# A change to a kernel

A Trainium2 kernel in Tile. Each change is traced through the code before it is run; then its result is given, and at the end why.

## The inputs

From the reference program:

~~~python
D_MODEL = 1024
BATCH = 1
SEQ = 512
DEPTH = 2
N_MIXERS = 2
D_FF = ((8 * D_MODEL // 3 + 127) // 128) * 128
HALF_STEP = 0.5
RMS_EPS = 1e-6
MASK_VALUE = -1e30
NSA_HEAD_DIM = 64
NSA_HEADS = D_MODEL // NSA_HEAD_DIM
NSA_KV_HEADS = NSA_HEADS // 4
NSA_GROUP = NSA_HEADS // NSA_KV_HEADS
CMP_BLOCK = 32
CMP_STRIDE = 16
CMP_HIDDEN = NSA_HEAD_DIM
SEL_BLOCK = 64
N_SELECT = 16
WINDOW = 512
Q_BLOCK = 32
FORCED_SCORE = 1e4
NSA_IN = NSA_HEADS * NSA_HEAD_DIM + 6 * NSA_KV_HEADS * NSA_HEAD_DIM + 3 * NSA_HEADS
RWKV_HEAD_DIM = 64
RWKV_HEADS = D_MODEL // RWKV_HEAD_DIM
DECAY_LORA = max(32, int(round(1.8 * D_MODEL ** 0.5 / 32)) * 32)
AAA_LORA = max(32, int(round(1.8 * D_MODEL ** 0.5 / 32)) * 32)
GATE_LORA = max(32, int(round(0.6 * D_MODEL ** 0.8 / 32)) * 32)
GN_EPS = 64e-5
RWKV_IN = 3 * D_MODEL + DECAY_LORA + AAA_LORA + GATE_LORA
kernel_name = 'hybrid_nsa_rwkv7_macaron_sandwich'
_first_inputs = setup_inputs
_narrow_inputs = setup_inputs
~~~

The reference program's inputs, by name, type and shape:

~~~text
x: float32 [1, 512, 1024]
ffn1_norm_pre: float32 [2, 1024]
ffn1_w_gu: float32 [2, 1024, 5632]
ffn1_w_down: float32 [2, 2816, 1024]
ffn1_norm_post: float32 [2, 1024]
mix_norm_pre: float32 [2, 1024]
nsa_w_in: float32 [1, 1024, 2608]
nsa_pe_k: float32 [1, 32, 64]
nsa_w_ck1: float32 [1, 32, 64, 64]
nsa_w_ck2: float32 [1, 64, 64]
nsa_pe_v: float32 [1, 32, 64]
nsa_w_cv1: float32 [1, 32, 64, 64]
nsa_w_cv2: float32 [1, 64, 64]
nsa_w_out: float32 [1, 1024, 1024]
rwkv_mu: float32 [1, 6, 1024]
rwkv_w_in: float32 [1, 1024, 3360]
rwkv_w0: float32 [1, 1024]
rwkv_w_w2: float32 [1, 64, 1024]
rwkv_a0: float32 [1, 1024]
rwkv_w_a2: float32 [1, 64, 1024]
rwkv_w_g2: float32 [1, 160, 1024]
rwkv_k_k: float32 [1, 1024]
rwkv_k_a: float32 [1, 1024]
rwkv_r_k: float32 [1, 16, 64]
rwkv_gn_w: float32 [1, 1024]
rwkv_gn_b: float32 [1, 1024]
rwkv_w_out: float32 [1, 1024, 1024]
mix_norm_post: float32 [2, 1024]
ffn2_norm_pre: float32 [2, 1024]
ffn2_w_gu: float32 [2, 1024, 5632]
ffn2_w_down: float32 [2, 2816, 1024]
ffn2_norm_post: float32 [2, 1024]
~~~

## The kernel

This version passes the check below. Parts that the changes do not touch are left out, as marked.

~~~python
import math
from itertools import chain
from contextlib import ExitStack
import numpy as np
import concourse.bass as bass
import concourse.tile as tile
from concourse import mybir
from concourse.masks import make_identity
F32 = mybir.dt.float32
F32R = mybir.dt.float32r
AF = mybir.ActivationFunctionType
OP = mybir.AluOpType
AX = mybir.AxisListType
PSUM = bass.MemoryType.PSUM
P = 128
S = 512
D = 1024
KT = D // P
FF = 2816
FT = FF // P
NB = S // P
CH = 1024
TAIL = 3
NRAW = 3
NW = 4
# ... lines 26 to 29 left out
C = 64
GN_EPS = 64e-5
# ... lines 32 to 40 left out
NSP = 9
NSQ = 5
NPT = 6
def weave(first, *others, every=1):
    for i, _ in enumerate(first):
        for g in others:
            if i % every == 0:
                next(g, None)
class Fill:
    def __init__(self, *gs):
        self.all = (i for g in gs for i in g)
# ... lines 52 to 56 left out
class Net:
    def __init__(self, ctx, tc, io):
        self.tc, self.nc, self.io = tc, tc.nc, io
        nc = self.nc
        self.const = ctx.enter_context(tc.tile_pool(name="const", bufs=1))
        self.act = ctx.enter_context(tc.tile_pool(name="act", bufs=1))
        self.ps = ctx.enter_context(tc.tile_pool(name="ps", bufs=4, space=PSUM))
        dram = ctx.enter_context(tc.tile_pool(name="park", bufs=1, space=bass.MemoryType.DRAM))
        self.hpark = dram.tile([S, D], F32, name="hpark")
        self.dram = dram
        self.ident = self.const.tile([P, P], F32, name="ident")
        self.mhalf = self.const.tile([P, 16], F32, name="mhalf")
        nc.vector.memset(self.mhalf, -0.5)
        self.wpool = ctx.enter_context(tc.tile_pool(name="wpool", bufs=1))
        self.chunk = 0
        self.stack = []
        self.turn = {}
        self.kinds = KINDS
        self.pins = {}
        self.first = []
    def cst(self, name):
        c0, n, rows = CONST[name]
# ... lines 79 to 83 left out
    def pop(self, n=1):
        for _ in range(n):
            self.stack.pop().__exit__(None, None, None)
# ... lines 87 to 104 left out
        self.slots = self.push("slots")
    def bank(self, kind="bank"):
        k = self.kinds[kind]
        i = self.turn.get(kind, 0)
        self.turn[kind] = i + 1
        tag = f"p{k[i % len(k)]}"
        return self.ps.tile([P, 512], F32, tag=tag, name=tag, bufs=1)
    def slot(self, dtype=F32, shape=(P, S)):
        return self.slots.tile(list(shape), dtype, tag="slot", name="slot", bufs=self.nslots)
    def small(self, shape, name, bufs=4, dtype=F32):
        return self.work.tile(list(shape), dtype, tag=name, name=name, bufs=bufs)
# ... lines 116 to 133 stand in the diff
            (eng or nc.vector).tensor_sub(lo, raw, hi.bitcast(F32))
        return raw, hi, lo
    def ahead(self, c0):
        c, self.chunk = self.chunk, c0
        for _ in range(4):
            raw = self.raw_weights()
            hi, lo = [[self.slot(F32R) for _ in range(2)] for _ in range(2)]
            for i in range(2):
                self.split(raw[:, S * i:S * i + S], hi[i], lo[i])
            self.first.append((raw, hi, lo))
        self.chunk = c
    def gain(self, name, i, tag):
        g = self.hpool.tile([P, D], F32, tag=tag, name=tag)
        self.nc.sync.dma_start(out=g, in_=self.io[name][i:i + 1, :].to_broadcast([P, D]))
# ... lines 148 to 155 stand in the diff
    def xn(self):
        return self.work.tile([P, D], F32, name="xn", bufs=4)
    def early_pair(self):
        t = self.xn().bitcast(F32R)
        return t[:, 0:S], t[:, S:2 * S]
    def junk(self):
        return self.small([P, 512], "junk", 1)
    def rstd(self, src, half=1.0):
        nc = self.nc
        ss = self.small([P, 2], "ss")
        for q in range(2):
            nc.scalar.activation(self.junk(), src[q], AF.Square, scale=1.0 / (half * math.sqrt(D)),
                                 accum_out=ss[:, q:q + 1])
        r = self.small([P, 2], "rstd")
        nc.vector.tensor_scalar(r[:, 0:1], ss[:, 0:1], ss[:, 1:2], 1e-6 / half ** 2, op0=OP.add, op1=OP.add)
        nc.gpsimd.tensor_tensor(r[:, 1:2], r[:, 0:1], self.mhalf[:, 0:1], op=OP.pow)
        return r[:, 1:2]
    def prenorm(self, b, g, alone=False):
        nc = self.nc
        lo, hi = [slice(q * 512, q * 512 + 512) for q in range(2)]
# ... lines 176 to 184 left out
    def by_feat(self, x, q, kind):
        t = self.bank(kind)
        for j in range(4):
            kt = q * 4 + j
            self.nc.tensor.transpose(t[:, j * P:(j + 1) * P], x[:, kt * P:(kt + 1) * P], self.ident)
        return t.rearrange("p (k c) -> p k c", k=4)
    def to_feat(self, b, x, xh, xl, kind=None):
        for q in range(2):
            tv = self.by_feat(x, q, kind or ("bank", "bank", "sc", "pt")[b])
            ks, tb = slice(q * 4, q * 4 + 4), slice(b * P, b * P + P)
# ... lines 195 to 205 left out
    def to_x(self, name, i, g=None):
        xh = self.act.tile([P, KT, S], F32R, name="xh")
        xl = self.act.tile([P, KT, S], F32R, name="xl")
        g = g or self.gain(name, i, "gpre")
        def after(b, alone=False):
            self.to_feat(b, self.prenorm(b, g, alone), xh, xl)
        return xh, xl, after
    def feat_tile(self, out, xh, xl, w=None, ts=slice(0, S)):
        raw, hi, lo = w or self.weights()
        part = lambda t, k: t[k // 4][:, P * (k % 4):P * (k % 4) + P] if isinstance(t, list) else t[:, P * k:P * k + P]
        for kt in range(KT):
# ... lines 217 to 223 left out
        pb = [self.bank() for _ in range(4)]
        for th in range(2):
# ... lines 226 to 228 left out
    def tok_proj(self, n, src, gpost, half, after, ahead=False):
# ... lines 230 to 292 left out
        sa, sb = self.xn(), self.xn()
        s1, s2, s3, s4 = sa[:, 512:1024], sa[:, 0:512], sb[:, 0:512], sb[:, 512:1024]
        ws = []
        def pair(src, n):
            hi = self.wpool.tile([P, CH], F32R, name="whi", bufs=NW)
# ... lines 298 to 308 left out
        def prod(bank, w, h, x, more=False):
# ... lines 310 to 312 left out
        A, B, E = [self.bank(k) for k in ("sa", "sb", "se")]
        p, q = [self.small([P, S], "sp", NSQ) for _ in range(2)]
        p1, p2, q1, q2 = p[:, 0:H], p[:, H:S], q[:, 0:H], q[:, H:S]
# ... lines 316 to 331 left out
    def ffn(self, xh, xl, gpost, after, ahead=False):
# ... lines 333 to 357 left out
    def nsa(self, xh, xl):
        nc, io = self.nc, self.io
# ... lines 360 to 391 left out
            cw[t] = [self.wpool.tile([P, CH], F32, tag="raw", name="raw", bufs=NRAW).rearrange("p (i c) -> p i c", i=16),
                     loc.tile([P, 16], F32, name=f"cpe{t}"), loc.tile([64, P], F32, name=f"cw2{t}")]
# ... lines 394 to 521 left out
        def turned(g):
            tp = self.bank()
            for b in range(NB):
                nc.tensor.transpose(tp[:, b * P:b * P + P], scs[g][:, b].rearrange("p u n -> p (u n)"), self.ident)
            pcts[g] = scs[g].rearrange("p b u n -> p (b u n)")
            nc.scalar.activation(pcts[g], tp, AF.Copy)
            yield
        def biases(g):
            for u in range(4):
                t = loc.tile([P, S], F32, name="bias", bufs=NBIAS)
# ... lines 532 to 581 left out
        def combine(g):
# ... lines 583 to 594 left out
            for j in range(2):
# ... lines 596 to 602 left out
                for br, dst in ((0, y), (1, o[:, 1, j])):
                    bc = self.bank("sc")
# ... lines 605 to 609 left out
        def steps(*gs):
            for g in gs:
                yield from g
# ... lines 613 to 620 left out
        self.kinds = NSA_KINDS
        bias, sums, ps, os = {}, {}, {}, {}
        fill = Fill(vproj(), gproj(), compressed(0), qproj(2), turned(0), qproj(3), compressed(1), kproj(1, 0), turned(1),
# ... lines 624 to 627 left out
        for r, (g, b, _, brs) in enumerate(rounds):
            ahead, m = iter(()), 0
            if r + 1 < len(rounds):
                f, c, items, _ = rounds[r + 1]
# ... lines 632 to 650 left out
        self.kinds = KINDS
        self.pop(2)
        return opair
    def to_u(self, name, i):
        u = self.act.tile([P, KT, S], F32, tag="xh", name="xh")
        g = self.gain(name, i, "gpre")
        def after(b):
            x = self.prenorm(b, g)
            for q in range(2):
                tv = self.by_feat(x, q, "bank" if b < 2 else ("sc", "pt")[b - 2])
                o = u[:, q * 4:q * 4 + 4, b * P:(b + 1) * P]
                if q or b < 2:
                    self.nc.scalar.activation(o, tv, AF.Copy)
                else:
                    self.nc.vector.tensor_copy(o, tv)
        return u, after
    def rwkv(self, u, layer):
        nc, io = self.nc, self.io
        KAPPA = math.exp(-0.5)
# ... lines 670 to 676 stand in the diff
        vp = self.push("rwkv")
        big = lambda: vp.tile([P, D], F32, tag="big", name="big", bufs=8)
        two = lambda: vp.tile([P, D], F32, tag="two", name="two", bufs=2)
        ab = lambda: vp.tile([P, 4 * D], F32, tag="ab", name="ab", bufs=4)
        tmp = lambda: vp.tile([P, S], F32, name="tmp", bufs=4)
        halves = lambda t: [t.bitcast(F32R)[:, S * i:S * i + S] for i in range(2)]
        self.xn = big
        self.junk = lambda: vp.tile([P, 512], F32, tag="tb", name="junk", bufs=2)
        prm = vp.tile([P, 19 * KT], F32, name="prm")
        nc.sync.dma_start(out=prm[:, 0:12 * KT], in_=io["rwkv_prm"])
        mu = lambda i, kt: prm[:, i * KT + kt:i * KT + kt + 1]
        omu = lambda i, kt: mu(13 + i, kt)
        par = lambda i, j: prm[:, (6 + i) * KT + j:(6 + i) * KT + j + 1]
        W0, A0, KK, KA, RK, GB, OKA = range(7)
        for d, s, n in ((6 + OKA, 6 + KA, 1), (13, 0, 6)):
            nc.vector.tensor_scalar(prm[:, d * KT:(d + n) * KT], prm[:, s * KT:(s + n) * KT], -1.0, 1.0,
# ... lines 693 to 701 stand in the diff
        nc.sync.dma_start(out=ind.rearrange("p k h -> p (k h)"), in_=self.cst("ind"))
        sel = vp.tile([64, CH], F32R, name="sel")
        st = big()
        nc.sync.dma_start(out=st[0:64], in_=self.cst("sel"))
        nc.gpsimd.tensor_copy(sel, st[0:64])
        keep = big()[:, 0:S]
        nc.vector.memset(keep, 1.0)
        nc.vector.memset(keep[:, 0:S:C], 0.0)
        vpark = self.dram.tile([S, D], F32, name="vpark")
        gpark = self.dram.tile([P + 32, S], F32, name="gpark")
# ... lines 712 to 714 left out
        pc = vp.tile([P, KT, NC], F32, name="pc")
        bonx = vp.tile([P, NC, KT, 2], F32, name="bonx")
        v3 = lambda t: t.rearrange("p (c t) -> p c t", t=C)
        turn = [0]
        def either():
            turn[0] += 1
            return nc.vector if turn[0] % 3 else nc.gpsimd
        def mix(i, kt, eng):
            t = big()
            h, l = halves(t)
            x = vp.tile([P, S], F32, tag="tb", name="tb", bufs=2)
            nc.scalar.activation(x, u[:, kt, :], AF.Copy, scale=omu(i, kt))
            nc.vector.scalar_tensor_tensor(x[:, 1:], u[:, kt, 0:S - 1], mu(i, kt), x[:, 1:], op0=OP.mult, op1=OP.add)
            nc.scalar.activation(h, x, AF.Copy)
            eng.tensor_sub(l, x, h.bitcast(F32))
            return h, l
        AB = [[ab().rearrange("p (j c t) -> p j c t", j=4, c=NC) for _ in range(2)] for _ in range(2)]
        sides = lambda j: [t[:, j % 4] for t in AB[j // 4]]
        def decay():
            self.chunk = base
            view = lambda t: t.rearrange("p (k c) -> p k c", k=KT)
            w = view(self.raw_weights())
            wm = [view(self.wpool.tile([P, CH], F32R, name="whi", bufs=NW).bitcast(F32)) for _ in range(2)]
            for r in range(2):
                for i, t in zip((16 + r, 3 + r), wm):
                    m = prm[:, i * KT:(i + 1) * KT].rearrange("p (k o) -> p k o", o=1).to_broadcast([P, KT, 64])
                    nc.vector.tensor_tensor(t[:, :, own[r]], w[:, :, own[r]], m, op=OP.mult)
            pb = self.bank()
            for th in range(2):
                t0 = HS * th
                for kt in range(KT):
                    nc.tensor.matmul(pb[:, t0:t0 + HS], wm[0][:, kt, :], u[:, kt, t0:t0 + HS],
                                     start=kt + th == 0, stop=False, skip_group_check=True)
                t1 = max(t0, 1)
                for kt in range(KT):
                    nc.tensor.matmul(pb[:, t1:t0 + HS], wm[1][:, kt, :], u[:, kt, t1 - 1:t0 + HS - 1],
                                     start=False, stop=th == 1 and kt == KT - 1, skip_group_check=True)
                yield
            xs = halves(big())
            t = tmp()
            nc.scalar.activation(t[0:64], pb[0:64], AF.Tanh)
            for r, src in enumerate((t[0:64], pb[64:128])):
                nc.scalar.activation(xs[r][own[r]], src, AF.Copy)
                nc.vector.tensor_sub(xs[r][own[1 - r]], src, xs[r][own[r]].bitcast(F32))
            self.chunk = base + 3
            w2 = [self.weights() for _ in range(2)]
            for j in range(KT):
                js = slice(j * P, j * P + P)
# ... lines 763 to 781 stand in the diff
            for n, r0, pb in zip((P, 32), (0, P), pbs):
# ... lines 783 to 793 stand in the diff
                em = v3(tmp())
                nc.scalar.activation(em, cum, AF.Exp, scale=kap[:, 0:1])
                nc.scalar.activation(A[:, :, C:], cum, AF.Exp, scale=kap[:, 1:2])
                nc.gpsimd.tensor_mul(A[:, :, 0:C], aa, em)
                nc.vector.tensor_scalar(aa, aa, par(KA, j), par(OKA, j), op0=OP.mult, op1=OP.add)
# ... lines 799 to 811 stand in the diff
                            xs[kt] = mix(i, kt, eng())
                        for n in range(4):
                            ns, ws = slice(P * n, P * n + P), slice(512 * kk + P * n, 512 * kk + P * n + P)
                            if i == 2:
# ... lines 816 to 862 stand in the diff
                    c = HC * th + q % HC
                    for e in range(2):
                        nc.tensor.matmul(gb[own[e], q, :], B[own[e], c, 0:C], A[own[e], c, 0:C], start=True, stop=True)
                gs = vp.tile([P, 2 * HC, C], F32, tag="tb", name="tb", bufs=2)
                nc.vector.tensor_tensor(gs, gb, mask, op=OP.mult)
                nc.sync.dma_start(out=md[th][8 * jp:8 * jp + 8].rearrange("q e s t -> (e s) q t"), in_=gs)
# ... lines 869 to 890 stand in the diff
                    t = vp.tile([P, 256], F32, name="tmpi")[:, 0:n * m].rearrange("p (i k) -> p i k", i=n)
                    nc.gpsimd.tensor_tensor(t, ms[:, j, j + 1:32].rearrange("p (i o) -> p i o", o=1).to_broadcast([P, n, m]),
# ... lines 893 to 911 stand in the diff
                    for i in range(16):
                        for e in range(2):
                            r1, r2 = slice(64 * e, 64 * e + 32), slice(64 * e + 32, 64 * e + 64)
                            q = 16 * h + i
                            if w == 0:
                                nc.tensor.matmul(zv[r2, i, :], mt[r1, i, 32:64], t11[r1, q, :], start=True, stop=True)
                            else:
                                nc.tensor.matmul(zv[r1, i, :], z[r2, q, :], mt[r2, i, 32:64], start=True, stop=True)
                    for e in range(2):
                        r1, r2 = slice(64 * e, 64 * e + 32), slice(64 * e + 32, 64 * e + 64)
                        if w == 0:
# ... lines 923 to 929 stand in the diff
        def bonus():
            bon = self.bank("bon")
            for j in range(KT):
                A, B = sides(j)
                pr = tmp()
                nc.vector.scalar_tensor_tensor(v3(pr), A[:, :, C:], par(RK, j), B[:, :, C:], op0=OP.mult, op1=OP.mult)
                for b in range(NB):
                    nc.tensor.matmul(bon[:, 16 * b + 2 * j:16 * b + 2 * j + 2], pr[:, b * P:b * P + P],
                                     ind[:, j, 2 * j:2 * j + 2], start=True, stop=True)
                yield
            for b in range(NB):
                for r in range(2):
                    nc.vector.tensor_copy(bonx[hi, 2 * b + r].rearrange("p k e -> p (k e)"),
                                          bon[64 * r:64 * r + 64, 16 * b:16 * b + 16])
            yield
        def value(g, b, acc):
            t = tmp()
            if b % 2:
                nc.vector.tensor_copy(t, acc)
# ... lines 949 to 1058 stand in the diff
            raw, wh, wl = self.weights()
            gh, gl = halves(big())
            t = tmp()
            nc.sync.dma_start(out=t, in_=gpark[0:P])
            self.split(t, gh, gl)
            raw = self.raw_weights()
            wr, gr, t = self.wpool.tile([P, CH], F32R, name="whi", bufs=NW), halves(big())[0], tmp()
            for i in range(3):
                nc.sync.dma_start(out=t[32 * i:32 * i + 32], in_=gpark[P:P + 32])
            for x, y, q in ((wr, raw, 2), (gr, t, 1)):
                qs = slice(32 * q, 32 * q + 32)
                nc.scalar.activation(x[0:96], y[0:96], AF.Copy)
                nc.vector.tensor_sub(x[qs], y[qs], x[qs].bitcast(F32))
            terms = ((wh, gh), (wh, gl), (wl, gh), (wr[0:96], gr[0:96]))
            for jp in range(4):
                if jp % 2 == 0:
                    prs = ab().bitcast(F32R).rearrange("p (i w t) -> p i w t", i=4, w=2)
                ys = [tmp() for _ in range(2)]
# ... lines 1077 to 1083 stand in the diff
                        nc.scalar.activation(v3(ys[e][:, HS * th:HS * th + HS]), tv[:, :, e, :], AF.Identity,
                                             bias=par(GB, 2 * jp + e))
                for e in range(2):
                    i = 2 * jp + e
                    gp = self.bank("fin")
                    for n, (w, x) in enumerate(terms):
                        nc.tensor.matmul(gp, w[:, i * P:i * P + P], x, start=n == 0, stop=n == 3)
                    nc.vector.tensor_mul(ys[e], ys[e], gp)
                    pairs[i] = [prs[:, i % 4, w, :] for w in range(2)]
                    self.split(ys[e], *pairs[i])
                yield
# ... lines 1095 to 1112 stand in the diff
            nc.sync.dma_start(out=g, in_=io[nm][layer:layer + 1, :].to_broadcast([P, D]))
            gains.append(g)
        hh = ab().rearrange("p (b d) -> p b d", b=NB)
        self.h = [hh[:, b] for b in range(NB)]
        for b in range(NB):
# ... lines 1118 to 1124 stand in the diff
            w = self.weights()
            for kk in range(2):
                kt = 2 * kp + kk
                for b in range(NB):
                    self.mm3(acc[b], [t[:, b * P:b * P + P] for t in pairs[kt]],
                             [t[:, 512 * kk:512 * kk + 512] for t in w[1:]], kt == 0, kt == KT - 1)
        weave(fin)
        self.chunk = off + 4
        ws = [self.weights() for _ in range(4)]
        xh, xl = [self.act.tile([P, KT, S], F32R, tag=t, name=t) for t in ("xh", "xl")]
        self.turn["fin"] = 0
        for b in range(NB):
            other = self.bank("fin")
            for kt in range(KT):
# ... lines 1139 to 1144 left out
        self.kinds = KINDS
# ... lines 1146 to 1156 left out
def pack_nsa(w_in):
    q = pack_cols(w_in, 0, 8)
    kc, vc, ks, _, kw, _ = [pack_cols(w_in, 1024 + 256 * i, 2) for i in range(6)]
# ... lines 1160 to 1169 left out
def _consts():
# ... lines 1171 to 1186 left out
    ind = (h == 2 * p + (i // 64)[:, :, None]).astype(f)
    parts["ind"] = ind.reshape(P, KT * 32)
    sel = np.zeros((P, KT, P), f)
# ... lines 1190 to 1199 left out
CONST = {}
# ... lines 1201 to 1209 left out
    w2 = np.stack([np.concatenate([w, w]) for w in (w_w2, w_a2)])
# ... lines 1211 to 1222 left out
        xh, xl, after = net.to_x("ffn1_norm_pre", 0, g)
# ... lines 1224 to 1302 left out
    io = {k: nc.dram_tensor(f"in_{k}", v.shape, mybir.dt.from_np(v.dtype), kind="ExternalInput").ap()
          for k, v in arrays.items()}
# ... lines 1305 to 1309 left out
~~~

## The check

Each version is built for the chip and then run in the instruction-level simulator with its race detector on. The run must end, and the outputs must be finite and agree with the reference within bounds. A version can fail by a data race, a semaphore race, a deadlock, NaN or inf, wrong values, a read of memory that it has not written, or a refusal by the build. The simulator fills memory that was never written with NaN and refuses most reads of bytes that still belong to an earlier tile. Tile gives a tile its slot at its first write; tiles of one tag take their slots in the order in which the code first writes them, while other ready work may be reordered; a deadlock over slots is found when the kernel is built. The race detector takes semaphore waits and drains, with what follows from them, as order. Queue order serves between TensorE's matmuls and transposes, except in the row-tile case below; on another engine it does not order a compute instruction's write after an earlier compute instruction's read, whatever the distance. It also counts as data races, when nothing orders them, two engines on one PSUM bank and 32-partition quadrant, reads included; two matmuls from different row tiles of one tiling mode into one bank and quadrant; and two Pool instructions in which different Q7 cores both read or both write the same 16 partitions, the cores being counted from each operand's start partition. A wait on an engine's compute instruction covers its earlier compute instructions. Most reads of SBUF or PSUM bytes last written under another tensor's name are refused, padding included.

## Change 1, to the kernel above

~~~diff
--- before.py
+++ after.py
@@ -116,18 +116,19 @@
     def raw_weights(self, raw=None):
         if raw is None:
             raw = self.wpool.tile([P, CH], F32, name="raw", bufs=NRAW)
-        self.nc.sync.dma_start(out=raw, in_=self.io["wpack"][self.chunk])
+        self.last_raw = self.nc.sync.dma_start(out=raw, in_=self.io["wpack"][self.chunk])
         self.chunk += 1
         return raw
-    def weights(self, eng=None, pins=()):
+    def weights(self, eng=None, pins=(), raw=None):
         nc = self.nc
-        raw = self.raw_weights()
+        if raw is None:
+            raw = self.raw_weights()
         hi = self.wpool.tile([P, CH], F32R, name="whi", bufs=NW)
         lo = self.wpool.tile([P, CH], F32R, name="wlo", bufs=NW)
         with ExitStack() as ctx:
             for a, _ in pins:
                 ctx.enter_context(self.tc.issue_after(a.ins))
-            nc.scalar.activation(hi, raw, AF.Copy)
+            self.last_hi = nc.scalar.activation(hi, raw, AF.Copy)
         with ExitStack() as ctx:
             for _, b in pins:
                 ctx.enter_context(self.tc.issue_after(b.ins))
@@ -148,8 +149,9 @@
         return g
     def mm3(self, out, lhs, rhs, start, stop, more=False):
         for i, (a, b) in enumerate(((0, 0), (0, 1), (1, 0))):
-            self.nc.tensor.matmul(out, lhs[a], rhs[b], start=start and i == 0, stop=stop and i == 2,
-                                  skip_group_check=more)
+            m = self.nc.tensor.matmul(out, lhs[a], rhs[b], start=start and i == 0, stop=stop and i == 2,
+                                      skip_group_check=more)
+        return m
     def split(self, src, hi, lo, eng=None):
         i = self.nc.scalar.activation(hi, src, AF.Copy)
         return i, (eng or self.nc.vector).tensor_sub(lo, src, hi.bitcast(F32))
@@ -670,7 +672,7 @@
         NC, HC, HS = S // C, S // C // 2, S // 2
         base = self.chunk
         self.kinds = {"bank": (0, 1, 2, 3, 4, 5), "low": (3, 4, 5, 6), "ot": (6, 7), "bon": (7,), "iv": (6, 7),
-                      "g": (0, 1, 2, 3), "yb": (4, 5), "sb": (6, 7), "fin": (4, 5, 6, 7)}
+                      "acc": (0, 1, 2, 3), "g": (0, 1), "tr": (2, 3), "y": (4, 5), "d": (6, 7), "fin": (4, 5, 6, 7)}
         self.kinds.update({f"f{b}": (b, 4 + b) for b in range(NB)})
         self.turn = {}
         self.open_work()
@@ -693,9 +695,6 @@
                                     op0=OP.mult, op1=OP.add)
         own = [slice(0, 64), slice(64, 128)]
         lo, hi = own
-        gnw = vp.tile([P, 512], F32, name="gnw")
-        for e in range(2):
-            nc.sync.dma_start(out=gnw[own[e], :], in_=io["rwkv_gnw"][e:e + 1, :].to_broadcast([64, 512]))
         tri = vp.tile([P, 2 * C], F32, name="tri")
         nc.sync.dma_start(out=tri, in_=self.cst("tri"))
         ind = vp.tile([P, KT, 32], F32, name="ind")
@@ -763,19 +762,20 @@
                 pw, pa = [self.bank("low") for _ in range(2)]
                 for r, out in enumerate((pw, pa)):
                     nc.tensor.matmul(out, w2[r][1][:, js], xs[r], start=True, stop=False)
-                    nc.tensor.matmul(out, w2[r][2][own[r], js], xs[r][own[r]], start=False, stop=True)
+                    nc.tensor.matmul(out, w2[r][2][:, js], xs[r], start=False, stop=True)
                 B = sides(j)[1]
                 nc.scalar.activation(cums[j], pw, AF.Sigmoid, bias=par(W0, j))
                 nc.scalar.activation(B[:, :, C:], v3(pa), AF.Sigmoid, bias=par(A0, j))
                 nc.vector.tensor_tensor_scan(cums[j], keep, cums[j], 0.0, OP.mult, OP.add)
                 yield
+        gx, gs = [], []
         def gate():
             self.chunk = base + 1
             part = lambda t, kt, n: t[:, kt * P:kt * P + n]
             ws = [self.weights() for _ in range(2)]
             pbs = [self.bank() for _ in range(2)]
             for kt in range(KT):
-                x = mix(5, kt, nc.gpsimd)
+                x = gx[kt]
                 for n, w, pb in zip((P, 32), ws, pbs):
                     self.mm3(pb[0:n], [part(t, kt, n) for t in w[1:]], x, kt == 0, kt == KT - 1)
                 yield
@@ -783,11 +783,15 @@
                 t = tmp()
                 nc.scalar.activation(t[0:n], pb[0:n], AF.Sigmoid)
                 nc.sync.dma_start(out=gpark[r0:r0 + n], in_=t[0:n])
+                gs.append(t[0:n, S - 1:S])
         def decays():
             kap = self.small([P, 2], "kap", 1)
             last = sides(KT - 1)[1][:, NC - 1, 2 * C - 1:]
             for i, k in enumerate((KAPPA, -KAPPA)):
                 nc.vector.tensor_scalar(kap[:, i:i + 1], last, 0.0, k, op0=OP.mult, op1=OP.add)
+                for g in gs:
+                    n = g.shape[0]
+                    nc.vector.scalar_tensor_tensor(kap[0:n, i:i + 1], g, 0.0, kap[0:n, i:i + 1], op0=OP.mult, op1=OP.add)
             for j in range(KT):
                 A, B = sides(j)
                 cum, aa = v3(cums[j]), B[:, :, C:]
@@ -799,13 +803,19 @@
                 nc.gpsimd.tensor_mul(aa, aa, em)
                 nc.gpsimd.tensor_copy(pc[:, j, :], A[:, :, 2 * C - 1])
                 yield
-        def dense(i, off, evict, eng, other=iter(())):
+        anchor, raws = {}, {}
+        def load(n):
+            if n not in raws:
+                self.chunk = base + n
+                raws[n] = self.raw_weights()
+            return raws.pop(n)
+        def dense(i, off, evict, eng, other=iter(()), done=None):
             xs = {}
             for g in range(2):
                 acc = [self.bank() for _ in range(4)]
                 for kp in range(KT // 2):
-                    self.chunk = base + off + 4 * g + kp
-                    w = self.weights()
+                    w = self.weights(raw=load(off + 4 * g + kp))
+                    anchor["act"], anchor["sp"] = self.last_hi, self.last_raw
                     for kk in range(2):
                         kt = 2 * kp + kk
                         if g == 0:
@@ -816,47 +826,49 @@
                                 lhs, rhs = [t[:, ns] for t in xs[kt]], [t[:, 512 * kk:512 * kk + 512] for t in w[1:]]
                             else:
                                 lhs, rhs = [t[:, ws] for t in w[1:]], xs[kt]
-                            self.mm3(acc[n], lhs, rhs, kt == 0, kt == KT - 1)
+                            anchor["pe"] = self.mm3(acc[n], lhs, rhs, kt == 0, kt == KT - 1)
                         next(other, None)
                         yield
                 for n in range(4):
                     evict(g, n, acc[n])
                     yield
-        n2 = []
+                if done:
+                    yield from done(g)
+        n2 = {}
         def key(g, n, acc):
             j = 4 * g + n
             A, B = sides(j)
-            if j == 0:
-                n2.append(self.bank("bon"))
+            if n == 0:
+                n2[g] = self.bank("bon")
             sq, kk = tmp(), v3(tmp())
             nc.scalar.activation(sq, acc, AF.Square, scale=par(KK, j))
             nc.scalar.activation(kk, v3(acc), AF.Copy, scale=par(KK, j))
             nc.vector.tensor_mul(B[:, :, C:], B[:, :, C:], v3(acc))
-            nc.tensor.matmul(n2[0][0:32, :], ind[:, j, :], sq, start=j == 0, stop=j == KT - 1)
+            nc.tensor.matmul(n2[g][0:32, :], ind[:, j, :], sq, start=n == 0, stop=n == 3)
             nc.gpsimd.tensor_mul(B[:, :, 0:C], kk, A[:, :, 0:C])
             nc.gpsimd.tensor_copy(A[:, :, 0:1], kk[:, :, 0:1])
             nc.vector.tensor_mul(A[:, :, 1:C], kk[:, :, 1:], A[:, :, C:2 * C - 1])
-        rinv = vp.tile([64, S], F32R, name="rinv")
-        def root():
-            t = tmp()[0:32]
-            nc.scalar.activation(t, n2[0][0:32, :], AF.Sqrt)
+        def root(g, ts=slice(0, S)):
+            t = tmp()[0:32, ts]
+            r = rinv[g][:, ts]
+            nc.scalar.activation(t, n2[g][0:32, ts], AF.Sqrt)
             nc.vector.tensor_scalar(t, t, 1e-12, None, op0=OP.max)
             nc.vector.reciprocal(t, t)
-            self.split(t, rinv[0:32], rinv[32:64])
-        def normalise(th):
-            cs = slice(HC * th, HC * th + HC)
-            for j in range(KT):
-                pb = self.bank("ot")[:, 0:HS]
-                nc.tensor.matmul(pb, sel[:, j * P:j * P + P], rinv[:, HS * th:HS * th + HS], start=True, stop=True)
+            self.split(t, r[0:32], r[32:64])
+        def normalise(g, c0, n):
+            cs, ts = slice(c0, c0 + n), slice(c0 * C, (c0 + n) * C)
+            for j in range(4 * g, 4 * g + 4):
+                pb = self.bank("ot")[:, 0:n * C]
+                nc.tensor.matmul(pb, sel[:, j * P:j * P + P], rinv[g][:, ts], start=True, stop=True)
                 A, B = sides(j)
-                nc.vector.tensor_mul(B[:, cs, 0:C], B[:, cs, 0:C], v3(pb))
-                nc.vector.tensor_mul(A[:, cs, 0:C], A[:, cs, 0:C], v3(pb))
+                for t in (B, A):
+                    nc.vector.tensor_mul(t[:, cs, 0:C], t[:, cs, 0:C], v3(pb))
                 yield
-        md = {}
-        def systems(th):
-            md[th] = self.dram.tile([32, 2, C, C], F32, name=f"md{th}")
+        md = [self.dram.tile([32, 2, C, C], F32, name=f"md{th}") for th in range(2)]
+        rinv = [vp.tile([64, S], F32R, name="rinv", bufs=2) for _ in range(2)]
+        def systems(g, th):
             mask = tri[:, 0:C].rearrange("p (o t) -> p o t", o=1).to_broadcast([P, 2 * HC, C])
-            for jp in range(KT // 2):
+            for jp in range(2 * g, 2 * g + 2):
                 gb = self.bank("ot").rearrange("p (q t) -> p q t", t=C)
                 for q in range(2 * HC):
                     A, B = sides(2 * jp + q // HC)
@@ -869,22 +881,23 @@
                 yield
         inv = [[wide[:, D * (2 * th + h):D * (2 * th + h) + D].rearrange("p (q t) -> p q t", t=C) for h in range(2)]
                for th in range(2)]
-        def invert(th):
-            td = self.dram.tile([2, P, 1024], F32, name=f"td{th}")
-            iv = lambda n: two().rearrange("p (q t) -> p q t", q=32)
-            hq = [slice(0, 16), slice(16, 32)]
-            ms = iv("ms")
-            for k in range(2):
-                ks = slice(32 * k, 32 * k + 32)
-                nc.sync.dma_start(out=ms[64 * k:64 * k + 64], in_=md[th][:, :, ks, ks].rearrange("q e s t -> (q e) s t"))
-            T = iv("T")
-            nc.gpsimd.memset(T, 0.0)
-            nc.gpsimd.memset(T.rearrange("p i k -> p (i k)")[:, 0:1024:33], 1.0)
+        iv = lambda: two().rearrange("p (q t) -> p q t", q=32)
+        hq = [slice(0, 16), slice(16, 32)]
+        Ts = {}
+        def corners(th):
             for h, mt in enumerate(inv[th]):
                 for e in range(2):
                     nc.sync.dma_start(out=mt[64 * e:64 * e + 32, :, 32:64],
                                       in_=md[th][hq[h], e, 0:32, 32:64].rearrange("q s t -> s q t"))
                     nc.gpsimd.memset(mt[64 * e + 32:64 * e + 64, :, 0:32], 0.0)
+        def blocks(th):
+            ms = iv()
+            for k in range(2):
+                ks = slice(32 * k, 32 * k + 32)
+                nc.sync.dma_start(out=ms[64 * k:64 * k + 64], in_=md[th][:, :, ks, ks].rearrange("q e s t -> (q e) s t"))
+            T = Ts[th] = iv()
+            nc.gpsimd.memset(T, 0.0)
+            nc.gpsimd.memset(T.rearrange("p i k -> p (i k)")[:, 0:1024:33], 1.0)
             for j in range(31):
                 n, m = 31 - j, j + 1
                 with self.tc.high_priority():
@@ -893,19 +906,27 @@
                                             T[:, j:j + 1, 0:m].to_broadcast([P, n, m]), op=OP.mult)
                     nc.gpsimd.tensor_tensor(T[:, j + 1:32, 0:m], T[:, j + 1:32, 0:m], t, op=OP.subtract)
                 yield
-            tt = iv("tt")
+        def whole(th):
+            with ExitStack() as ctx:
+                for i in anchor.values():
+                    ctx.enter_context(self.tc.issue_after(i.ins))
+                double(th)
+        def double(th):
+            td = self.dram.tile([2, P, 1024], F32, name=f"td{th}")
+            T = Ts[th]
+            tt = iv()
             nc.scalar.activation(tt, T.rearrange("p i k -> p k i"), AF.Copy)
             nc.sync.dma_start(out=td[1], in_=T.rearrange("p i k -> p (i k)"))
             nc.sync.dma_start(out=td[0], in_=tt.rearrange("p k i -> p (k i)"))
             tv = td.rearrange("w (b q e) (k i) -> w b e k q i", b=2, e=2, k=32)
-            t11 = iv("t11")
+            t11 = iv()
             for e in range(2):
                 nc.sync.dma_start(out=t11[64 * e:64 * e + 32], in_=tv[1, 0, e])
                 for h, mt in enumerate(inv[th]):
                     for k in range(2):
                         r0 = 64 * e + 32 * k
                         nc.sync.dma_start(out=mt[r0:r0 + 32, :, 32 * k:32 * k + 32], in_=tv[0, k, e, :, hq[h], :])
-            z = iv("z")
+            z = iv()
             for w in range(2):
                 for h, mt in enumerate(inv[th]):
                     zv = self.bank("iv").rearrange("p (q t) -> p q t", q=16)
@@ -923,7 +944,6 @@
                             nc.scalar.activation(z[r2, hq[h], :], zv[r2], AF.Copy)
                         else:
                             nc.scalar.activation(mt[r1, :, 32:64], zv[r1], AF.Copy, scale=-1.0)
-                    yield
         def receive(g, n, acc):
             A = sides(4 * g + n)[0]
             nc.vector.tensor_mul(A[:, :, C:], A[:, :, C:], v3(acc))
@@ -949,110 +969,140 @@
             else:
                 nc.scalar.activation(t, acc, AF.Copy)
             nc.sync.dma_start(out=vpark[b * P:b * P + P, 512 * g:512 * g + 512], in_=t)
-        St, yn, bv, lss = {}, {}, {}, {}
-        room = {}
-        def place(k, at, n):
-            return room[0][:, at + n * k:at + n * k + n]
-        def X(hf, c):
-            return place((2 * c + hf) % 4, 0, 512).rearrange("p (j e d) -> p j e d", j=4, e=2)
-        def quad(k, at):
-            return place(k, at, 256).rearrange("p (j d) -> p j d", j=4)
-        def load_step(hf, c):
+        NU, NX = 2 * NC, 6
+        heads = [(j, e) for j in range(4) for e in range(2)]
+        St, yn, bv, Gm, Tt, Y, Dn, rm, vr, vs = [{} for _ in range(10)]
+        mask = vp.tile([P, P], F32, name="mask")
+        nc.vector.tensor_copy(mask, tri)
+        nc.vector.memset(mask[lo, 0:C], 0.0)
+        quad = lambda t: t.rearrange("p (j d) -> p j d", j=4)
+        bc = lambda t: t.rearrange("p (j o) -> p j o", o=1).to_broadcast([P, 4, C])
+        def places():
+            t = self.act.tile([P, KT * S], F32, tag="xh", name="xh")
+            X = [t[:, 512 * i:512 * i + 512].rearrange("p (j e d) -> p j e d", j=4, e=2) for i in range(NX)]
+            nc.gpsimd.memset(t[lo, 0:512 * NX], 0.0)
+            t = t[:, 512 * NX:]
+            for h in range(2):
+                St[h], rm[h] = quad(t[:, 512 * h:512 * h + 256]), quad(t[:, 512 * h + 256:512 * h + 512])
+            more = [tmp() for _ in range(4)]
+            s1 = [quad(more[2][:, 256 * h:256 * h + 256]) for h in range(2)]
+            nc.sync.dma_start(out=more[3][0:64], in_=io["rwkv_gnw"][0:1, :].to_broadcast([64, 512]))
+            nc.sync.dma_start(out=more[3][64:128], in_=io["rwkv_gnw"][1:2, :].to_broadcast([64, 512]))
+            for h in range(2):
+                Y[h], Dn[h] = self.bank("y"), self.bank("d")
+            return X, s1, [quad(more[i // 2][:, 256 * (i % 2):256 * (i % 2) + 256]) for i in range(4)], more[3]
+        def products(u):
+            c, hf = divmod(u, 2)
             A, B = AB[hf]
-            la, lb = lss[hf, c] = [big().rearrange("p (n t) -> p n t", n=8) for _ in range(2)]
-            for e in range(2):
-                nc.sync.dma_start(out=la[lo, e:8:2, :], in_=A[own[e], :, c, :])
             gb = [self.bank("g") for _ in range(2)]
             for j in range(4):
                 for e in range(2):
                     nc.tensor.matmul(gb[e][:, j * P:j * P + P], B[own[e], j, c, :], A[own[e], j, c, :],
                                      start=True, stop=True)
-            mask = tri.rearrange("p (o t) -> p o t", o=1).to_broadcast([P, 4, P])
+            return gb
+        def masked(u, gb):
+            gm = Gm[u] = big().rearrange("p (e j t) -> p e j t", e=2, j=4)
             for e in range(2):
-                gv = gb[e].rearrange("p (j t) -> p j t", j=4)
-                nc.vector.tensor_tensor(la[hi, e:8:2, :], gv[hi], mask[hi], op=OP.mult)
-                nc.vector.tensor_tensor(lb[lo, 4:8, C * e:C * e + C], gv[lo, :, C:], mask[lo, :, C:], op=OP.mult)
-            tp = self.bank("g")
+                nc.vector.tensor_tensor(gm[:, e], gb[e].rearrange("p (j t) -> p j t", j=4),
+                                        mask.rearrange("p (o t) -> p o t", o=1).to_broadcast([P, 4, P]), op=OP.mult)
+        def turned(u):
+            c, hf = divmod(u, 2)
+            if hf == 0:
+                Tt[c] = big()
+            tp = self.bank("tr")
             for j in range(4):
-                nc.tensor.transpose(tp[:, j * P:j * P + P], B[:, j, c, :], self.ident)
-            nc.scalar.activation(lb[:, 0:4, :], tp.rearrange("p (j t) -> p j t", j=4), AF.Copy)
-        def open_step(hf, c):
-            x = X(hf, c)
-            if c == 0:
-                nc.gpsimd.memset(x[lo], 0.0)
-            nc.sync.dma_start(out=x[hi].rearrange("p j e d -> p (j e d)"),
+                nc.tensor.transpose(tp[:, j * P:j * P + P], AB[hf][1][:, j, c, :], self.ident)
+            nc.scalar.activation(Tt[c][:, 512 * hf:512 * hf + 512], tp, AF.Copy)
+        def given(u, x):
+            c, hf = divmod(u, 2)
+            out = quad(Dn[hf][:, 0:256])
+            for j, e in heads:
+                nc.tensor.matmul(out[own[e], j, :], Gm[u][:, e, j, 0:C], x[:, j, e, :], start=j == 0, stop=c == 0 and j == 3,
+                                 skip_group_check=True)
+        def cycle(u, X, s1, bvs, gw):
+            c, hf = divmod(u, 2)
+            now, old = 0 <= u < NU, 0 <= u - 1 < NU
+            lc, lh = divmod(u - 1, 2)
+            if old:
+                x = X[(u - 1) % NX]
+                sa = quad(Dn[lh][:, 256:512])
+                for j, e in heads:
+                    nc.tensor.matmul(sa[own[e], j, :], inv[lc // HC][lh][own[e], HC * j + lc % HC, :], rm[lh][own[e], j, :],
+                                     start=True, stop=True)
+                for e in range(2):
+                    nc.scalar.activation(x[lo, :, e, :], sa[own[e]], AF.Copy)
+            if now:
+                A = AB[hf][0]
+                if c:
+                    for i, out in ((0, quad(Dn[hf][:, 0:256])), (C, quad(Y[hf][:, 0:256]))):
+                        for j, e in heads:
+                            nc.tensor.matmul(out[own[e], j, :], A[own[e], j, c, i:i + C], St[hf][own[e], j, :],
+                                             start=i > 0 and j == 0, stop=i == 0 and j == 3, skip_group_check=True)
+                nc.scalar.activation(rm[hf], quad(Dn[hf][:, 0:256]), AF.Copy, scale=-1.0)
+            if old:
+                if lc < NC - 1:
+                    ds = quad(Dn[lh][:, 256:512])
+                    for j, e in heads:
+                        nc.tensor.matmul(ds[own[e], j, :], Tt[lc][:, 512 * lh + P * j + C * e:512 * lh + P * j + C * e + C],
+                                         x[:, j, e, :], start=True, stop=True)
+                y = quad(Y[lh][:, 0:256])
+                for j, e in heads:
+                    nc.tensor.matmul(y[own[e], j, :], Gm[u - 1][:, e, j, C:], x[:, j, e, :], start=lc == 0 and j == 0, stop=j == 3,
+                                     skip_group_check=True)
+                if lc < NC - 1:
+                    t = ds
+                    if lc:
+                        t = s1[lh]
+                        nc.vector.tensor_add(t, St[lh], ds)
+                    pcb = pc[:, 4 * lh:4 * lh + 4, lc:lc + 1].to_broadcast([P, 4, C])
+                    nc.vector.tensor_mul(St[lh], t, pcb)
+                sm = self.small([P, 4], "gs")
+                nc.vector.tensor_reduce(sm, y, axis=AX.X, op=OP.add)
+                nc.vector.tensor_scalar(sm, sm, -1.0 / C, None, op0=OP.mult)
+            if u + 1 < NU:
+                given(u + 1, X[(u + 1) % NX])
+            k = u - 2
+            if 0 <= k < NU:
+                vr[k] = self.small([P, 4], "gv")
+                for j in range(4):
+                    nc.scalar.activation(self.small([P, C], "gsq", 2), yn[k][:, j, :], AF.Square, accum_out=vr[k][:, j:j + 1])
+                nc.vector.tensor_scalar(vr[k], vr[k], 1.0 / C, GN_EPS, op0=OP.mult, op1=OP.add)
+                vs[k] = self.small([P, 4], "gr")
+                nc.gpsimd.tensor_tensor(vs[k], vr[k], self.mhalf[:, 0:4], op=OP.pow)
+            k = u - 3
+            if 0 <= k < NU:
+                nc.vector.tensor_tensor(yn[k], yn[k], bc(vs[k]), op=OP.mult)
+                nc.vector.tensor_tensor(yn[k], yn[k], gw.rearrange("p (k d) -> p k d", k=KT)[:, 4 * (k % 2):4 * (k % 2) + 4, :],
+                                        op=OP.mult)
+                nc.gpsimd.tensor_tensor(yn[k], yn[k], bv[k], op=OP.add)
+            if u + 1 < NU:
+                d, h = divmod(u + 1, 2)
+                bv[u + 1] = bvs[(u + 1) % 4]
+                for e in range(2):
+                    bx = bonx[hi, d, 4 * h:4 * h + 4, e:e + 1].to_broadcast([64, 4, C])
+                    nc.gpsimd.tensor_tensor(bv[u + 1][own[e]], X[(u + 1) % NX][hi, :, e, :], bx, op=OP.mult)
+            if u + 2 < NU:
+                turned(u + 2)
+                masked(u + 2, products(u + 2))
+            if old:
+                th, cl = divmod(lc, HC)
+                if cl == 0:
+                    yt[th, lh] = (two if th else big)().rearrange("p (c j d) -> p c j d", c=HC, j=4)
+                yn[u - 1] = yt[th, lh][:, cl]
+                for j in range(4):
+                    nc.scalar.activation(yn[u - 1][:, j, :], y[:, j, :], AF.Identity, bias=sm[:, j:j + 1])
+        yt = {}
+        def fetch(u, X):
+            c, hf = divmod(u, 2)
+            nc.sync.dma_start(out=X[u % NX][hi].rearrange("p j e d -> p (j e d)"),
                               in_=vpark[c * C:c * C + C, hf * 512:hf * 512 + 512])
-            bv[hf, c] = quad((2 * c + hf) % 4, 2048)
-            for e in range(2):
-                bx = bonx[hi, c, 4 * hf:4 * hf + 4, e:e + 1].to_broadcast([64, 4, C])
-                nc.gpsimd.tensor_tensor(bv[hf, c][own[e]], x[hi, :, e, :], bx, op=OP.mult)
-        def step(hf, c):
-            th, cl = divmod(c, HC)
-            heads = [(j, e) for j in range(4) for e in range(2)]
-            x = X(hf, c)
-            la, lb = lss[hf, c]
-            yb = self.bank("yb")[:, 0:256].rearrange("p (j d) -> p j d", j=4)
-            sb = self.bank("sb").rearrange("p (w j d) -> p w j d", w=2, j=4)
-            sa, ds = sb[:, 0], sb[:, 1]
-            for j, e in heads:
-                nc.tensor.matmul(ds[own[e], j, :], la[:, 2 * j + e, 0:C], x[:, j, e, :], start=True, stop=True)
-            rhs = quad(hf, 3072)
-            nc.scalar.activation(rhs, ds, AF.Copy, scale=-1.0)
-            for j, e in heads:
-                nc.tensor.matmul(yb[own[e], j, :], la[:, 2 * j + e, C:], x[:, j, e, :], start=j == 0, stop=False)
-            for j, e in heads:
-                nc.tensor.matmul(sa[own[e], j, :], inv[th][hf][own[e], HC * j + cl, :], rhs[own[e], j, :],
-                                 start=True, stop=True)
-            for e in range(2):
-                nc.scalar.activation(x[lo, :, e, :], sa[own[e]], AF.Copy)
-            if c < NC - 1:
-                for j, e in heads:
-                    nc.tensor.matmul(ds[own[e], j, :], lb[:, j, C * e:C * e + C], x[:, j, e, :], start=True, stop=True)
-                pcb = pc[:, 4 * hf:4 * hf + 4, c:c + 1].to_broadcast([P, 4, C])
-                xn = X(hf, c + 1)
-                s1 = quad(hf, 3584)
-                t = ds
-                if c:
-                    nc.vector.tensor_add(s1, s1, ds)
-                    t = s1
-                for e in range(2):
-                    nc.vector.tensor_mul(xn[lo, :, e, :], t[own[e]], pcb[own[e]])
-                (nc.gpsimd if c else nc.vector).tensor_mul(s1, t, pcb)
-            for j, e in heads:
-                nc.tensor.matmul(yb[own[e], j, :], lb[lo, 4 + j, C * e:C * e + C], x[lo, j, e, :], start=False, stop=j == 3)
-            if cl == 0:
-                yn[th, hf] = (two if th else big)().rearrange("p (c j d) -> p c j d", c=HC, j=4)
-            nc.scalar.activation(yn[th, hf][:, cl], yb, AF.Copy)
-        def norm(hf, c):
-            th, cl = divmod(c, HC)
-            bc = lambda t: t.rearrange("p (j o) -> p j o", o=1).to_broadcast([P, 4, C])
-            yc = yn[th, hf][:, cl]
-            sm = self.small([P, 4], "gs")
-            nc.vector.tensor_reduce(sm, yc, axis=AX.X, op=OP.add)
-            nc.vector.tensor_scalar(sm, sm, -1.0 / C, None, op0=OP.mult)
-            nc.vector.tensor_tensor(yc, yc, bc(sm), op=OP.add)
-            sq = self.small([P, 4, C], "gsq", 1)
-            nc.scalar.activation(sq, yc, AF.Square)
-            vr = self.small([P, 4], "gv")
-            nc.vector.tensor_reduce(vr, sq, axis=AX.X, op=OP.add)
-            nc.vector.tensor_scalar(vr, vr, 1.0 / C, GN_EPS, op0=OP.mult, op1=OP.add)
-            rs = self.small([P, 4], "gr")
-            nc.gpsimd.tensor_tensor(rs, vr, self.mhalf[:, 0:4], op=OP.pow)
-            nc.vector.tensor_tensor(yc, yc, bc(rs), op=OP.mult)
-            nc.vector.tensor_tensor(yc, yc, gnw.rearrange("p (k d) -> p k d", k=KT)[:, 4 * hf:4 * hf + 4, :], op=OP.mult)
-            nc.gpsimd.tensor_tensor(yc, yc, bv[hf, c], op=OP.add)
-        def run():
-            for c in range(NC):
-                for hf in range(2):
-                    load_step(hf, c)
-                    open_step(hf, c)
-                with self.tc.high_priority():
-                    for hf in range(2):
-                        step(hf, c)
-                        if c:
-                            norm(hf, c - 1)
-            for hf in range(2):
-                norm(hf, NC - 1)
+        def run(X, s1, bvs, gw):
+            E = mybir.EngineType
+            with self.tc.manual_schedule(engines={E.PE, E.DVE, E.Activation, E.Pool}):
+                for u in range(-1, NU + 3):
+                    cycle(u, X, s1, bvs, gw)
+                    if u >= 1 and u + NX - 1 < NU:
+                        fetch(u + NX - 1, X)
         pairs = {}
         def finish():
             self.chunk = base + 29
@@ -1077,7 +1127,7 @@
                 for th in range(2):
                     tp = self.bank("fin")
                     for c in range(HC):
-                        yv = yn[th, jp // 2][:, c, 2 * (jp % 2):2 * (jp % 2) + 2, :]
+                        yv = yt[th, jp // 2][:, c, 2 * (jp % 2):2 * (jp % 2) + 2, :]
                         nc.tensor.transpose(tp[:, c * P:c * P + P], yv.rearrange("p j d -> p (j d)"), self.ident)
                     tv = tp.rearrange("p (c e t) -> p c e t", c=HC, e=2)
                     for e in range(2):
@@ -1095,18 +1145,39 @@
         def steps(*gs):
             for g in gs:
                 yield from g
-        weave(decay())
-        weave(gate())
-        weave(steps(dense(1, 5, key, either, decays())))
-        root()
-        weave(steps(normalise(0), systems(0)))
+        low = decay()
+        next(low)
+        gx.extend(mix(5, kt, nc.vector) for kt in range(KT))
+        weave(low, gate())
         vec = lambda: nc.vector
-        fill = steps(normalise(1), systems(1), dense(0, 13, receive, vec), bonus(), dense(2, 21, value, vec))
-        weave(invert(0), fill)
-        weave(invert(1), fill)
+        def heads_of(g):
+            if g == 0:
+                root(0)
+                yield from normalise(0, 0, NC)
+                yield from steps(systems(0, 0), systems(0, 1))
+        weave(steps(dense(1, 5, key, vec, decays(), heads_of)))
+        for th in range(2):
+            root(1, slice(HS * th, HS * th + HS))
+            weave(normalise(1, HC * th, HC))
+            weave(systems(1, th))
+            corners(th)
+        weave(blocks(0), dense(0, 13, receive, vec))
+        weave(bonus())
+        fill = dense(2, 21, value, vec)
+        for _ in range(9):
+            next(fill)
+        whole(0)
+        weave(blocks(1), fill)
         weave(fill)
-        room[0] = self.act.tile([P, KT * S], F32, tag="xh", name="xh")
-        run()
+        X, *places = places()
+        for u in range(NX):
+            fetch(u, X)
+        for u in range(2):
+            turned(u)
+            masked(u, products(u))
+        self.kinds["iv"] = (2, 3)
+        whole(1)
+        run(X, *places)
         gains = []
         for nm in ("mix_norm_post", "ffn2_norm_pre"):
             g = big()
@@ -1118,7 +1189,7 @@
             nc.sync.dma_start(out=self.h[b], in_=self.hpark[b * P:b * P + P, :])
         fin = finish()
         off = base + 31
-        acc = [self.bank("g") for _ in range(4)]
+        acc = [self.bank("acc") for _ in range(4)]
         for kp in range(KT // 2):
             next(fin, None)
             self.chunk = off + kp
~~~

### Trace

1. The hunks in order:
   - `raw_weights`/`weights` record `last_raw` and `last_hi` and take an optional `raw`; `mm3` returns its last matmul.
   - `kinds`: "g" becomes banks 0,1; new "tr" 2,3, "y" 4,5, "d" 6,7 and "acc" 0-3.
   - `gnw` goes (2 KiB).
   - `decay`: the low-part matmul uses all 128 rows.
   - `gate` reads `gx`, and `gs` keeps two tmp tiles for `decays`.
   - `dense`: anchors, `load`, `done`.
   - `key`, `root`, `normalise`, `systems` are split by g; `rinv` has two copies.
   - `invert` is split into `corners`, `blocks`, `whole`, `double`.
   - The recurrence is rewritten as `cycle` under `manual_schedule`, with state in the "xh" tile and in four tmp tiles.
   - `finish` reads `yt`, and the driver is reordered.

2. Decay. `xs[r]` holds the high part in `own[r]` and the low part in the other half; w2 is stacked twice. `w2[r][2][:, js]` over all rows adds lo·(xhi+xlo), where lo·xhi stood. That is one more small correct term. All 128 rows are written by the two-line loop, so it closes.

3. Is there a slot cycle in "big" (8 slots)? First writes run `st`, `keep`, `gx0..7`, then decay's `xs`. `st` is freed by the copy to `sel`; `keep` lives until the last scan. So gx0..6 fill seven slots, gx7 takes gx0's and `xs` takes gx1's. gx0 and gx1 are freed by gate's kt=0 and kt=1 matmuls. The latter come after `xs` in the text, but need only ws, gx1 and the pbs banks 1 and 2, none of which depends on `xs`. As ready work they can go ahead, so there is no cycle.

4. Does gate finish? After `next(low)`, low has 1+8=9 yields. Gate yields 8 times, and its ninth `next` runs the sigmoid tail and fills `gs` with two views. `decays` reads them times 0.0; sigmoid is finite, so kap is unchanged. Chunks: decay sets base, gate base+1, decay base+3, each used before the next yield. whi goes wm0, wm1, ws0, ws1, w2, w2 on 4 slots; wm is free after the pb matmuls.

5. `n2[g]`: start n==0, stop n==3, bank 7. Heads outside g sum to 0, giving 1e12 after the reciprocal; `sel` multiplies these by 0, so they stay finite. "ot" also uses bank 7: `normalise(1, 0, 4)` comes between the two `root(1, …)` calls, while n2[1] is held until the second Sqrt. Four normalise and four systems tiles precede, so j=4 gets bank 6 and j=5 must wait for bank 7. The second Sqrt needs only n2[1] and a free tmp slot (normalise and systems take none), so it can issue ahead. It is a stall, not a cycle.

6. `md[th]`: `systems(0,th)` writes q 0..15 and `systems(1,th)` 16..31. `corners(th)` and `blocks(th)` come after both. "two" slots: ms0, T0, tt in ms0's, t11 in T0's, z in tt's, ms1 in t11's, T1 in z's. Each release depends on earlier work only. `dense` has 24 yields against 31 of `blocks`, so dense(0) ends inside the weave; dense(2), 9 yields in, also ends. The anchors are older instructions on their own engines, so their edges point backwards.

7. `places`: xh has 4096 columns; X takes 6×512=3072, St and rm 1024. Four tmp tiles hold bvs (two), s1 and gw, filling all four slots. `whole(1)` and `run` call no `tmp()`; `finish` does so after run. The unpack gives `10` names for 10 dicts, and `X, *places` gives four arguments to `run`.

8. Run, u=-1: `given(0)`, bv[0], and `turned(1)`, `masked(1)` again; the values are the same and the older Gm[1] is simply freed. Uninitialised reads? `given` reads x[lo], zeroed by the memset for all six X. Gm[lo, 0:C] is zero through `mask`; later x[lo] is a finite old sa.

9. Bits in PSUM. Cycle u puts sa and ds for u-1 in Dn[(u-1)%2], then `given(u+1)` opens its group in that same bank, after them. Cycle u+1 puts sa in the other bank, then adds A·St without start onto the open group. Could a `start=True` in 256:512 clear those bits? Between given(u+1) and its state matmuls, only Dn[u%2] gets sa. As the Trainium skill's PSUM page states, `first_mm` clears the whole 2 KiB bank on the written quadrants, so this order matters, and it holds. In Y, for c>0, A·St starts at j==0 for each e and the later y adds; Y holds nothing else.

10. Sharing a bank: DVE reads ds while `given(u+1)` writes that tile. Both sides are one tile and Tile serialises same-bank pairs of two engines within a tensor. Row tiles: e=0 writes quadrants 0-1, e=1 quadrants 2-3; products put each e in its own bank. No two row tiles of one mode meet in one quadrant.

11. Algebra: given plus A·St equals the old la·x with state in x[lo]. St = (St+ds)·pc matches the old s1 recursion. Y = A·St + Gm·x, where Gm's lo rows replace lb[lo,4+j]. Tt columns `512*lh+P*j+C*e` match lb's. At u=15, lc=7 only at u=15 and 16, where ds is skipped.

12. Slots under the fixed order. At `masked(u+2)` the live bigs are Gm u, u+1, u+2, two Tt and two yt[0]: 7 of 8. Gm[u-1] and the oldest Tt were last read earlier in the same cycle, so no wait looks forward. bvs: slot (u+5)%4 is rewritten in cycle u+4 after the add of bv[u+1]. X: `fetch(u+5)` fills X[(u-1)%6] after cycle u's reads. yt[1] takes both "two" slots, freed by `whole(1)`.

13. Legality: `tensor_add(t, St, ds)` has one PSUM input; Pool operands (X, bonx, bv, yn, vr) are SBUF. bv's writes start at 0 and 64 for both trips of a slot. Space: -2048 for gnw, +2048 for rinv, +512 for mask, and gsq falls from 1024 to 512: no growth.

14. `manual_schedule` is not described in the Trainium skill; program order on each of its engines was traced without a forward wait. The riskiest new access is the accumulation without start into Dn after `given`, closed by the alternating `hf` bank. No fault was met, so the forecast is a pass, with the remaining doubt on slots under fixed order.

Verdict before the run: it passes the check (chance of passing: 75 in 100).

### Result

The version passed the check. It also gave the right result on a Trainium2 chip.

## Why change 1 passed

A near version deadlocked:

~~~text
DeadlockException: Deadlock detected!
Tile p1_18903 (needed by I-18975, InstMatmult from kernel.py::152) is waiting for a slot of tag 'p1' (without tag= or offset=, a tile's tag is its name) of pool 'ps' (bufs=1); all of that tag's slots are held by p1_18901.
Tile whi_19179 (needed by I-19181, InstActivation from kernel.py::131) is waiting for a slot of tag 'whi' (without tag= or offset=, a tile's tag is its name) of pool 'wpool' (bufs=4); all of that tag's slots are held by whi_18962, whi_19024, whi_19087, whi_19149.
[cut]
~~~

From that version to this one:

~~~diff
--- before.py
+++ after.py
@@ -673,5 +673,5 @@
         base = self.chunk
         self.kinds = {"bank": (0, 1, 2, 3, 4, 5), "low": (3, 4, 5, 6), "ot": (6, 7), "bon": (7,), "iv": (6, 7),
-                      "g": (0, 1), "tr": (2, 3), "y": (4, 5), "d": (6, 7), "fin": (4, 5, 6, 7)}
+                      "acc": (0, 1, 2, 3), "g": (0, 1), "tr": (2, 3), "y": (4, 5), "d": (6, 7), "fin": (4, 5, 6, 7)}
         self.kinds.update({f"f{b}": (b, 4 + b) for b in range(NB)})
         self.turn = {}
@@ -1062,9 +1062,4 @@
             if u + 1 < NU:
                 given(u + 1, X[(u + 1) % NX])
-                d, h = divmod(u + 1, 2)
-                bv[u + 1] = bvs[(u + 1) % 4]
-                for e in range(2):
-                    bx = bonx[hi, d, 4 * h:4 * h + 4, e:e + 1].to_broadcast([64, 4, C])
-                    nc.gpsimd.tensor_tensor(bv[u + 1][own[e]], X[(u + 1) % NX][hi, :, e, :], bx, op=OP.mult)
             k = u - 2
             if 0 <= k < NU:
@@ -1081,4 +1076,10 @@
                                         op=OP.mult)
                 nc.gpsimd.tensor_tensor(yn[k], yn[k], bv[k], op=OP.add)
+            if u + 1 < NU:
+                d, h = divmod(u + 1, 2)
+                bv[u + 1] = bvs[(u + 1) % 4]
+                for e in range(2):
+                    bx = bonx[hi, d, 4 * h:4 * h + 4, e:e + 1].to_broadcast([64, 4, C])
+                    nc.gpsimd.tensor_tensor(bv[u + 1][own[e]], X[(u + 1) % NX][hi, :, e, :], bx, op=OP.mult)
             if u + 2 < NU:
                 turned(u + 2)
@@ -1100,7 +1101,7 @@
             with self.tc.manual_schedule(engines={E.PE, E.DVE, E.Activation, E.Pool}):
                 for u in range(-1, NU + 3):
+                    cycle(u, X, s1, bvs, gw)
                     if u >= 1 and u + NX - 1 < NU:
                         fetch(u + NX - 1, X)
-                    cycle(u, X, s1, bvs, gw)
         pairs = {}
         def finish():
@@ -1189,5 +1190,5 @@
         fin = finish()
         off = base + 31
-        acc = [self.bank("g") for _ in range(4)]
+        acc = [self.bank("acc") for _ in range(4)]
         for kp in range(KT // 2):
             next(fin, None)
~~~

The easiest place to break was the output projection: `acc = [self.bank("acc") for _ in range(4)]` needs four banks held together, because every `acc[b]` accumulates across all eight `kt` and is read out only after matmuls on the later weights `ws`. The change narrows "g" to `(0, 1)`. The added `"acc": (0, 1, 2, 3)` gives each accumulator its own tag, p0 to p3, as "g" `(0, 1, 2, 3)` did in the earlier passing kernel.

In the near version the list still took `self.bank("g")`. So `acc[1]` and `acc[3]` shared tag p1, and `acc[0]` and `acc[2]` shared p0. The message fits: p1_18903, needed by a matmul of `mm3`, waits for p1_18901, which cannot be released before its last `kt`. Later weights wait in turn on four held `whi` tiles, which the waiting matmuls of `acc[3]` still need; that `acc[1]` is read out only after matmuls on those later weights, which closes the cycle, is likely. The rule, one slot per tag with `bufs=1`, comes from the code and the message.

Two more edits separate the versions. The near one wrote bv[u+1] before adding bv[u-3] from the same slot, and fetched over `X[(u-1) % NX]` before cycle u read it. Both look like wrong values; not run, since the build stopped.

The rewritten recurrence holds because `given(u + 1)` follows the sa and ds matmuls of its bank, and the slot reuses come after their last reads.

The trace in hindsight. Steps 9 and 12 decided the recurrence: the alternating `hf` bank keeps the open group's bits, and slot (u+5)%4 is rewritten in cycle u+4 after bv[u+1] is added, while `fetch(u+5)` follows cycle u's reads. Step 12 thereby covers two of the near version's edits. The line that the deadlock turned on, `acc` on kind "acc", appears only in step 1's list; no step counts four live accumulators against their banks. Step 14 left `manual_schedule` as an open doubt; the build and the run settle it for this version. The slot-order arguments of steps 3, 5 and 12 are borne out by the build.

To carry over. When a change narrows the list of PSUM banks behind a shared kind, find every user of that kind and count how many of its tiles stay open at once, against one slot per tag.
